# A change to a kernel

A Trainium2 kernel in raw Bass. Each change is traced through the code before it is run; then its result is given, and at the end why.

## The inputs

From the reference program:

~~~python
D_MODEL = 1024
BATCH = 1
SEQ = 1024
DEPTH = 1
DEC_BATCH = 1
DEC_SEQ = 32
PAST_LEN = 512
CHUNK = 64
D_PLE = 256
D_MIX = D_MODEL
D_A = D_MIX // 4
H_A = 4
GMLP_CHUNK = 128
D_B = D_MIX // 4
CONV_W = 3
D_C = D_MIX // 2
H_C = 4
DV_C = D_C // H_C
DK_C = DV_C // 2
GATE_RANK = 16
GATE_TAU = 16.0
D_FF = 2816
EPS = 1e-6
SPLIT_SIZES = (D_A, D_A, D_B, D_B, D_B, H_C * DK_C, H_C * DK_C, D_C, D_C, GATE_RANK)
P_TOT = sum(SPLIT_SIZES)
SPLIT_IDX = tuple(int(s) for s in np.cumsum(SPLIT_SIZES)[:-1])
kernel_name = "hybrid_streaming_gmlp_conv_gla_step"
_drawn_inputs = setup_inputs
def setup_inputs(seed: int = 0) -> dict:
    key = jax.random.key(seed)
    ks = jax.random.split(key, 32)
    def nrm(k, shape, scale=1.0):
        return jax.random.normal(k, shape, jnp.float32) * scale
    def gain(k, shape):
        return 1.0 + 0.05 * jax.random.normal(k, shape, jnp.float32)
    return {
        "x_prompt": nrm(ks[0], (BATCH, SEQ, D_MODEL)),
        "x_sample": nrm(ks[1], (DEC_BATCH, DEC_SEQ, D_MODEL)),
        "p_prompt": nrm(ks[2], (DEPTH, BATCH, SEQ, D_PLE)),
        "p_sample": nrm(ks[3], (DEPTH, DEC_BATCH, DEC_SEQ, D_PLE)),
        "state_conv": nrm(ks[4], (DEPTH, DEC_BATCH, CONV_W - 1, D_B)),
        "state_gla": nrm(ks[5], (DEPTH, DEC_BATCH, H_C, DK_C, DV_C), 0.5),
        "norm_ffn1": gain(ks[6], (DEPTH, D_MODEL)),
        "w_ffn1_gate": nrm(ks[7], (DEPTH, D_MODEL, D_FF), D_MODEL ** -0.5),
        "w_ffn1_up": nrm(ks[8], (DEPTH, D_MODEL, D_FF), D_MODEL ** -0.5),
        "w_ffn1_down": nrm(ks[9], (DEPTH, D_FF, D_MODEL), D_FF ** -0.5),
        "norm_mix": gain(ks[10], (DEPTH, D_MODEL)),
        "w_in": nrm(ks[11], (DEPTH, D_MODEL, P_TOT), D_MODEL ** -0.5),
        "w_s": nrm(ks[12], (DEPTH, H_A, GMLP_CHUNK, GMLP_CHUNK), GMLP_CHUNK ** -0.5),
        "b_s": 1.0 + 0.01 * jax.random.normal(ks[13], (DEPTH, H_A, GMLP_CHUNK), jnp.float32),
        "conv_w": nrm(ks[14], (DEPTH, CONV_W, D_B), CONV_W ** -0.5),
        "w_gate2": nrm(ks[15], (DEPTH, GATE_RANK, H_C * DK_C), GATE_RANK ** -0.5),
        "b_gate2": nrm(ks[16], (DEPTH, H_C * DK_C), 0.1),
        "gla_norm": gain(ks[17], (DEPTH, D_C)),
        "w_o": nrm(ks[18], (DEPTH, D_MIX, D_MODEL), D_MIX ** -0.5),
        "norm_ffn2": gain(ks[19], (DEPTH, D_MODEL)),
        "w_ffn2_gate": nrm(ks[20], (DEPTH, D_MODEL, D_FF), D_MODEL ** -0.5),
        "w_ffn2_up": nrm(ks[21], (DEPTH, D_MODEL, D_FF), D_MODEL ** -0.5),
        "w_ffn2_down": nrm(ks[22], (DEPTH, D_FF, D_MODEL), D_FF ** -0.5),
        "norm_ple": gain(ks[23], (DEPTH, D_MODEL)),
        "w_ple_gate": nrm(ks[24], (DEPTH, D_MODEL, D_MODEL), D_MODEL ** -0.5),
        "w_ple_proj": nrm(ks[25], (DEPTH, D_PLE, D_MODEL), D_PLE ** -0.5),
        "final_norm": gain(ks[26], (D_MODEL,)),
    }
def setup_inputs(seed=0):
    import zlib
    import numpy as np
    out = dict(_drawn_inputs(seed))
    spreads = {}
    factors = {'b_s': 8.0, 'gla_norm': 3.966, 'norm_ffn2': 3.879, 'norm_ple': 8.0}
    for name, (base, spread) in spreads.items():
        noise = np.random.default_rng([zlib.crc32(name.encode()), seed]).standard_normal(out[name].shape)
        drawn = base * np.exp(spread * noise) if base else spread * noise
        out[name] = __import__('jax').numpy.asarray(drawn.astype(out[name].dtype))
    for name, factor in factors.items():
        out[name] = (out[name] * factor).astype(out[name].dtype)
    return out
~~~

## The kernel

This version passes the check below. Parts that the changes do not touch are left out, as marked.

~~~python
from contextlib import ExitStack
import concourse.bass as bass
from concourse import mybir
P = 128
F32 = mybir.dt.float32
F32R = mybir.dt.float32r
ALU = mybir.AluOpType
ACT = mybir.ActivationFunctionType
def hybrid_trunk(nc, a, o):
    (y_prompt, y_sample, conv_prompt, gla_prompt, conv_sample, gla_sample, v_sample) = o
    depth, batch, seq, d_ple = a["p_prompt"].shape
    _, dec_batch, dec, d = a["x_sample"].shape[0:1] + a["x_sample"].shape[0:1] + a["x_sample"].shape[1:]
    assert depth == 1 and batch == 1 and dec_batch == 1
    ff = a["w_ffn1_gate"].shape[2]
    T = seq + dec
    KT = d // P
    FT = ff // P
    NB = 3
    TB = T // NB
# ... lines 20 to 34 left out
    PAIRS = FT // 2
    KP = KT // 2
    HT, TQ = T // 2, T // 4
# ... lines 38 to 43 left out
    UP_UNITS = 2 * PAIRS
    DOWN_UNITS = NQ * len(CHUNKS)
    UNITS = UP_UNITS + DOWN_UNITS
    assert UNITS % 2 == 0 and UP_UNITS % 2 == 0 and CHUNKS[-1][1] - CHUNKS[-1][0] < KP
    SET_A, SET_B = 0, 1
    uses = [0, 0]
    released = [[], []]
# ... lines 51 to 67 left out
    g_r = g_big[NTILE:] + [take((SET_B, SET_A)[i % 2]) for i in range(3)]
    u_r = u_big[NTILE:] + [take_unit(g) for g in g_r[1:]]
    g_wo = [take((SET_A, SET_B)[j % 2]) for j in range(KT)]
    u_wo = [take_unit(g) for g in g_wo]
    g_gate = [take(SET_A) for _ in range(KT)]
    g_proj = [take(SET_B, counted=False) for _ in range(KT)]
    FIN_TILES = [range(0, TB // P), range(TB // P, 2 * TB // P), range(2 * TB // P, NTILE + 1)]
# ... lines 75 to 81 left out
    N_MIX_IN = GL_ROWS // rank + heads + 2
    def used_up(n):
        return done[n - 2]
    FIRST_PRODUCTS = 8
    FIRST_RING = (0, 1, 2, 6)
# ... lines 87 to 97 stand in the diff
    DRAINS = 4 * UP_UNITS + NPROD * DOWN_UNITS
    def drained(u, n, i=0):
        f, local = u // UNITS, u % UNITS
        if local < UP_UNITS:
            return DRAINS * f + 4 * local + n - 2 + 8 * i
        return DRAINS * f + 4 * UP_UNITS + NPROD * (local - UP_UNITS) + n - 2
    def gated(k, n, i=0):
        return 3 * k + n + 1 + 3 * i
    X_OP_AT = ({}, {})
    order = [(idx, m) for idx in (0, 1, 7, 5, 2) for m in range(KP)] + [(4, None)]
    order += [(3, m) for m in range(KP)] + [(6, None)]
    for n, (idx, only) in enumerate(order):
        for m in range(KP) if only is None else (only,):
# ... lines 111 to 122 stand in the diff
        if m < KP - 1:
            return KP + (KP - 1) * late + m + 1
        return KP + 2 * (KP - 1) + late + 1
    ctx = ExitStack()
    with ctx:
# ... lines 128 to 153 left out
        SPARE = RING + NPROD * 2 * KP * P * 4
# ... lines 155 to 165 left out
        sr = at("sr", [P, 4, HT], F32, SPARE + P)
# ... lines 167 to 239 left out
        ps = ctx.enter_context(nc.psum_tensor("ps", [P, 8, 512], F32))
# ... lines 241 to 252 left out
        act_rd = sem("act_rd")
        dve_rd = sem("dve_rd")
        xop_hi = sem("xop_hi")
        xop_lo = sem("xop_lo")
# ... lines 257 to 260 left out
        t4_raw = sem("t4_raw")
# ... lines 262 to 270 left out
        log_set = sem("log_set")
# ... lines 272 to 277 left out
        free = [sem("free_a"), sem("free_b")]
# ... lines 279 to 293 left out
        sq_added = sem("sq_added")
# ... lines 295 to 297 left out
        r_set = sem("r_set")
# ... lines 299 to 396 left out
        def x_op_hi(f, idx):
            return op_hi[SLOT_OF[f][idx]]
        def x_op_lo(f, idx):
            return op_lo[SLOT_OF[f][idx]]
        def x_op_raw(f, idx):
            return op_raw[SLOT_OF[f][idx]]
        def chunk_of(u):
            return CHUNKS[(u % UNITS - UP_UNITS) // NQ]
        def pairs_of(u):
            if u % UNITS < UP_UNITS:
                return KP
            return chunk_of(u)[1] - chunk_of(u)[0]
        def last_of_chunk(u):
            n = u % UNITS
            return n == UP_UNITS - 1 or (n > UP_UNITS and (n - UP_UNITS) % NQ == NQ - 1 and n < UNITS - 1)
        def first_of_chunk(u):
            return u % UNITS >= UP_UNITS and (u % UNITS - UP_UNITS) % NQ == 0
        def up_before(u):
            return u // UNITS * UP_UNITS + u % UNITS
        def chunks_before(u):
            return u // UNITS * len(CHUNKS) + (u % UNITS - UP_UNITS) // NQ
        def over_token_tiles(eng, body):
            body(0, 0)
            body(0, 1)
            with eng.Fori(1, NTILE // 2) as p:
                body(p, 0)
# ... lines 423 to 431 stand in the diff
            return {1: r_sample, 2: r_sample_ffn, 3: ps[:, 3, TB:TB + dec]}[norm]
        def x_tokens(t):
            if t == NTILE:
                return xin_s[0:dec, :]
            return xin_a[:, t, :] if t < X_LOW else xin_b[:, t - X_LOW, :]
# ... lines 437 to 501 left out
        def _(sp):
            def load(n, src, dst=None):
                b = n % 2
                if n == 0:
                    sp.wait_ge(wop_lo, nth(NPROD, UNITS - 1, 0))
                elif n >= 2:
                    sp.wait_ge(w_lo, n - 1)
                if n == u_ple[0]:
                    sp.wait_ge(wop_lo, nth(NPROD, 2 * UNITS - 1, 0))
# ... lines 511 to 513 left out
            def load_up(u, w, cs, i=0):
                if not (isinstance(i, int) and u + 2 * i < 2):
                    sp.wait_ge(wop_lo, nth(NPROD, u - 1, 0, i))
                sp.dma_start(wpair[u % 2][:], column_tile(w, cs)).then_inc(wp_landed[u % 2], 16)
            def load_down(u, wd):
                sp.wait_ge(wop_lo, nth(NPROD, u - 1, 0))
# ... lines 520 to 667 left out
        def _(pool):
            def add_square(norm, j):
                pool.wait_ge(sq_set, KT * (norm - 1) + j + 1)
                if j > 1:
                    pool.wait_ge(sq_added, (KT - 1) * (norm - 1) + j - 1)
                pool.tensor_tensor(sum_of[norm][:], sum_of[norm][:], sq_of(norm, j)[:], ALU.add
                                   ).then_inc(sq_added, 1)
            def w_sums(u, i=0):
                npair = pairs_of(u)
                m = slice(0, npair)
                first = u % UNITS == 0
# ... lines 679 to 755 left out
            for c in range(2):
                pool.memset(zp[:, c, 0:2], 0.0)
                first = row_of["state_conv"] + c
# ... lines 759 to 792 left out
        def _(act):
            def split_hi(n, width=P):
# ... lines 795 to 797 left out
                if n == 0:
                    act.wait_ge(wop_lo, nth(NPROD, UNITS, 0))
                if n == u_ple[0]:
                    act.wait_ge(wop_lo, nth(NPROD, 2 * UNITS, 0))
                if width == rank:
                    act.activation(rank_parts(b, 0), rank_columns(b), ACT.Copy).then_inc(w_hi, 1)
                else:
                    act.activation(wh[b][:], staged(n)[:], ACT.Copy).then_inc(w_hi, 1)
# ... lines 806 to 815 left out
            def x_hi(norm, j):
                act.activation(xh_of(norm, j), x[:, j, :], ACT.Copy, scale=gain(norm, j)).then_inc(xg_hi, 1)
# ... lines 818 to 825 left out
            def first_norm_roots():
                act.wait_ge(x_sq, NTILE + 1)
                act.activation(rcol[:, 0:NTILE], ss[:, 0:NTILE], ACT.Sqrt, bias=eps[:], scale=1.0 / d)
                act.activation(rcol[0:dec, NTILE:NTILE + 1], ss[0:dec, NTILE:NTILE + 1], ACT.Sqrt,
                               bias=eps[0:dec], scale=1.0 / d).then_inc(rms_set, 1)
            def first_norm_copies():
                act.wait_ge(r_full, 1)
                act.activation(r[:, 0:seq].rearrange("p (b n) -> p b n", b=2), ps[:, 0:2, :], ACT.Copy)
                act.activation(r[:, seq:T], r_sample_of(0), ACT.Copy
                               ).then_inc(r_set, 1)
            def norm_log(norm):
                act.wait_ge(r_full, norm + 1)
                act.activation(r[:, seq:T], r_sample_of(norm), ACT.Ln, bias=eps[:])
                act.activation(r[:, 0:seq].rearrange("p (b n) -> p b n", b=2),
                               ps[:, r_banks(norm):r_banks(norm) + 2, :], ACT.Ln, bias=eps[:]).then_inc(log_set, 1)
            def norm_scale(norm):
                act.wait_ge(log_set, norm)
                act.activation(r[:], r[:], ACT.Exp, scale=-0.5).then_inc(r_set, 1)
            def w_op_hi(u, idx, i=0):
                npair = pairs_of(u)
                if idx in (0, 1, 6):
                    n, k = {0: (1, 1), 1: (1, 2), 6: (2, 2)}[idx]
                    wait_w_pair(act, u, n, i)
                    src = w_block(u, n, k, npair)
                else:
                    act.wait_ge(s_sum, nth(4, u, {3: 1, 2: 2, 4: 3, 5: 4}[idx], i))
                    src = wr_raw[idx][:, 0:npair]
                if u % UNITS > 0:
                    act.wait_ge(prod, made(u - 1, idx, i))
                act.activation(wr_hi[idx][:, 0:npair], src, ACT.Copy).then_inc(wop_hi, 1)
            def x_part_hi(f, idx, m):
                k, t = {0: (1, 1), 1: (2, 1), 5: (2, 2), 7: (1, 2)}[idx]
                act.activation(x_op_hi(f, idx)[:, m, :], x_block(k, t, m), ACT.Copy,
                               scale=gain(2 * f, 2 * m + k - 1)).then_inc(xop_hi, 1)
            def y12(f, m, idx):
                act.activation(x_op_raw(f, idx)[:, m, :], x_block(1, 2, m), ACT.Copy,
                               scale=gain(2 * f, 2 * m)).then_inc(y12_set, 1)
            def t1_hi(f, m, n):
                act.wait_ge(t1_raw, n)
                act.activation(x_op_hi(f, 3)[:, m, :], x_op_raw(f, 3)[:, m, :], ACT.Copy,
                               scale=gain(2 * f, 2 * m)).then_inc(xop_hi, 1)
            def t2_hi(f, m):
                act.wait_ge(t2_raw, KP * f + m + 1)
                act.activation(x_op_hi(f, 2)[:, m, :], x_op_raw(f, 2)[:, m, :], ACT.Copy
                               ).then_inc(xop_hi, 1)
            def t3_late_hi(m):
                act.wait_ge(t3_raw, t3_at(1, m, True))
                act.activation(x_op_hi(1, 4)[:, m, :], x_op_raw(1, 4)[:, m, :], ACT.Copy).then_inc(xop_hi, 1)
            def p_hi_round(g):
# ... lines 875 to 883 stand in the diff
            def silu(q):
                act.activation(sr[:, q, :], sr[:, q, :], ACT.Silu).then_inc(silu_set, 1)
            def h_part_hi(u, n):
                c = chunks_before(u)
                p0, p1 = chunk_of(u)
                f = u // UNITS
                act.wait_ge(hop_in[n], 16 * (c + 1))
                act.activation(x_op_hi(f, n)[:, 0:p1 - p0], x_op_raw(f, n)[:, KP - (p1 - p0):KP], ACT.Copy
                               ).then_inc(hop_hi, 1)
            def gate(f, it, i=0):
                u, k = UNITS * f + 2 * it, PAIRS * f + it
                act.wait_ge(h_set, 3 * (k - 1) + 1 + 3 * i)
                first_sum(u, 0, sr[:, 0, :], i)
# ... lines 897 to 899 left out
                first_sum(u, 2, sr[:, 1, :], i)
                act.wait_ge(g_set, gated(k, 1, i))
                silu(0)
                first_sum(u, 3, sr[:, 2, :], i)
# ... lines 904 to 912 left out
            def up(f, it, i=0, last=False):
# ... lines 914 to 920 left out
                act.wait_ge(dve_rd, drained(u - 1, 4, i))
# ... lines 922 to 939 left out
            def down(f, w):
# ... lines 941 to 943 left out
                for idx in (0, 1, 3, 2, 4, 5, 6):
# ... lines 945 to 954 left out
                    if 0 < before < NQ - 1 and idx in (1, 3):
                        act.wait_ge(dve_rd, drained(u, 0))
                        square(norm, 2 * (before - 1) + idx // 3)
                    if before == NQ - 1:
                        if idx == 0:
                            act.wait_ge(dve_rd, drained(u, 0))
# ... lines 961 to 971 left out
                        elif idx == 4:
                            split_hi(u_va[0] if f == 0 else u_ple[1])
                        elif idx == 5:
                            act.wait_ge(dve_rd, drained(u, 6))
                            x_hi(norm, KT - 2)
                            square(norm, KT - 2)
                        elif idx == 6:
                            act.wait_ge(dve_rd, drained(u, 7))
                            x_hi(norm, KT - 1)
                            square(norm, KT - 1)
            def ffn_rest(f):
# ... lines 983 to 985 left out
                    gate(f, 1, i)
                    up(f, 1, i)
                gate(f, PAIRS - 1)
                up(f, PAIRS - 1, last=True)
                for w in range(DOWN_UNITS):
# ... lines 991 to 997 stand in the diff
                    norm_scale(2)
                w_op_hi(u + 1, 3)
                w_op_hi(u + 1, 2)
                w_op_hi(u + 1, 4)
                act.wait_ge(g_set, gated(PAIRS * f, 1))
# ... lines 1003 to 1009 left out
            def first_hi(n):
                act.wait_ge(w0_landed[n // 2], 16)
                act.activation(wr_hi[FIRST_RING[n]][:], w_block(0, *FIRST_LEFT[n]), ACT.Copy).then_inc(wop_hi, 1)
            def first_copy(q, at_product, n, t):
                act.wait_ge(prod, at_product)
                act.activation(two(sr[:, q, :]), first_result(n, t), ACT.Copy).then_inc(act_rd, 1)
# ... lines 1016 to 1054 left out
            first_sum(1, 0, hq[:, 0, :])
            act.wait_ge(t3_raw, KP)
            act.activation(x_op_hi(0, 4)[:], x_op_raw(0, 4)[:], ACT.Copy).then_inc(xop_hi, 1)
            first_norm_roots()
            t1_hi(0, 0, 1)
            t1_hi(0, 1, 1)
            first_sum(1, 2, hq[:, 3, :])
            t1_hi(0, 2, 1)
            t1_hi(0, 3, 1)
# ... lines 1064 to 1070 stand in the diff
            for n, q in enumerate((0, 2, 1, 3)):
                act.wait_ge(g_set, n + 1)
                silu(q)
            w_op_hi(2, 3)
            w_op_hi(2, 2)
            w_op_hi(2, 4)
# ... lines 1077 to 1083 left out
            act.activation(w2_parts, w2[0:GL_ROWS, :], ACT.Copy).then_inc(w2_set, 1)
            act.wait_ge(free[g_gl[0]], released[g_gl[0]][g_gl[1]])
            act.activation(gl_parts, gl, ACT.Copy).then_inc(gl_set, 1)
# ... lines 1087 to 1110 left out
            def mixers(p, e, w=P):
                t = 2 * p + e
                first = isinstance(t, int) and t == 0
                if first:
                    act.wait_ge(zeroed, 3)
                    act.wait_ge(free[SET_B], released[SET_B][g_qkv[0][1]])
                    act.wait_ge(free[SET_A], released[SET_A][g_qkv[1][1]])
# ... lines 1118 to 1125 left out
                act.wait_ge(full[SET_A], g_big[0][1] + t)
                act.activation(wh[n % 2][:], wst[n % 2][:], ACT.Copy).then_inc(w_hi, 1)
# ... lines 1128 to 1130 left out
                act.activation(v_n[0:w, :], ps[0:w, 3, :], ACT.Copy).then_inc(v_n_set, 1)
# ... lines 1132 to 1168 left out
            def gate_silu(h):
                s, use = g_r[h]
                act.wait_ge(free[s], released[s][use])
                act.activation(r_gate[:], r_gate[:], ACT.Silu).then_inc(r_silu, 1)
            def y_part(k):
# ... lines 1174 to 1185 left out
                act.activation(xh[:, k, :], y_of(k), ACT.Copy).then_inc(y_hi, 1)
# ... lines 1187 to 1215 left out
            for j in range(KT):
# ... lines 1217 to 1236 left out
                act.wait_ge(free[s], released[s][use])
                if j == KT - 2:
                    x_part_hi(1, 0, KP - 1)
# ... lines 1240 to 1243 left out
                if m == 0:
                    act.wait_ge(y_lo, KT)
                if m < KP - 1:
                    x_part_hi(1, 0, m)
                x_part_hi(1, 1, m)
# ... lines 1249 to 1265 stand in the diff
                if j == 0:
                    p_hi_round(0)
                    p_hi_round(1)
                    act.wait_ge(p_in, 48)
                    act.activation(wph[:, :, 0:P], wpst[:, :, 0:P], ACT.Copy).then_inc(wp_hi, 1)
# ... lines 1271 to 1273 left out
                elif j < KT - 1:
                    split_hi(u_ple[j + 1])
                if j == 0:
                    act.activation(wph[:, :, P:d], wpst[:, :, P:d], ACT.Copy).then_inc(wp_hi, 1)
                if j < KT - 1:
                    act.wait_ge(free[SET_A], released[SET_A][g_gate[j][1]])
# ... lines 1280 to 1282 left out
            def last_sigmoid(blk):
                cs = slice(blk * TB, blk * TB + TB)
# ... lines 1285 to 1313 left out
        def _(dve):
            def split_lo(n, width=P):
                b = n % 2
                dve.wait_ge(w_hi, n + 1)
                if width == rank:
                    dve.tensor_tensor(rank_parts(b, 1), rank_columns(b), rank_parts(b, 0).bitcast(F32),
                                      ALU.subtract).then_inc(w_lo, 1)
# ... lines 1321 to 1337 left out
            def add_square(norm, j):
                dve.wait_ge(sq_set, KT * (norm - 1) + j + 1)
                if j > 1:
                    dve.wait_ge(sq_added, (KT - 1) * (norm - 1) + j - 1)
                dve.tensor_tensor(sum_of[norm][:], sum_of[norm][:], sq_of(norm, j)[:], ALU.add
                                  ).then_inc(sq_added, 1)
            def w_op_lo(u, idx, i=0):
                npair = pairs_of(u)
                m = slice(0, npair)
                dve.wait_ge(wop_hi, nth(NPROD, u, HI_AT[idx], i))
                if idx in (0, 1, 6):
                    n, k = {0: (1, 1), 1: (1, 2), 6: (2, 2)}[idx]
                    src = w_block(u, n, k, npair)
                else:
                    if idx in (2, 3):
                        dve.wait_ge(s_sum, nth(4, u, 4 if idx == 2 else 2, i))
                    src = wr_raw[idx][:, m]
                dve.tensor_tensor(wr_lo[idx][:, m], src, wr_hi[idx][:, m].bitcast(F32), ALU.subtract
                                  ).then_inc(wop_lo, 1)
            def w_sum(u, n, i=0):
# ... lines 1358 to 1364 left out
                elif n == 2:
                    dve.wait_ge(s_sum, nth(4, u, 1, i))
                    dve.tensor_tensor(wr_raw[2][:, m], wr_raw[3][:, m], w_block(u, 1, 1, npair), ALU.subtract
                                      ).then_inc(s_sum, 1)
                elif n == 3:
                    dve.wait_ge(prod, made(u - 1, 4, i))
                    dve.tensor_tensor(wr_raw[4][:, m], w_block(u, 1, 1, npair), w_block(u, 2, 1, npair),
                                      ALU.subtract).then_inc(s_sum, 1)
                else:
                    dve.wait_ge(prod, made(u - 1, 5, i))
                    dve.wait_ge(s_sum, nth(4, u, 2, i))
                    dve.tensor_tensor(wr_raw[5][:, m], w_block(u, 1, 2, npair), wr_raw[2][:, m], ALU.subtract
                                      ).then_inc(s_sum, 1)
            def x_part_lo(f, idx, m):
                k, t = {0: (1, 1), 1: (2, 1), 5: (2, 2), 7: (1, 2)}[idx]
                dve.wait_ge(xop_hi, X_OP_AT[f][idx, m])
                dve.scalar_tensor_tensor(x_op_lo(f, idx)[:, m, :], x_block(k, t, m),
                                         gain(2 * f, 2 * m + k - 1), x_op_hi(f, idx)[:, m, :].bitcast(F32),
                                         ALU.mult, ALU.subtract).then_inc(xop_lo, 1)
            def t1_sum(f, m0, m1):
                dve.tensor_tensor(x_op_raw(f, 3)[:, m0:m1, :], x_block(1, 2)[:, m0:m1], x_block(1, 1)[:, m0:m1],
                                  ALU.subtract).then_inc(t1_raw, 1)
            def t3_sum(f, m):
                dve.wait_ge(y12_set, t3_at(f, m))
                dve.scalar_tensor_tensor(x_op_raw(f, 4 if f == 0 else 2)[:, m, :], x_block(2, 2, m),
                                         gain(2 * f, 2 * m + 1), x_op_raw(f, 2)[:, m, :],
                                         ALU.mult, ALU.subtract).then_inc(t3_raw, 1)
            def t3_late_sum(m):
                dve.wait_ge(y12_set, t3_at(1, m, True))
                dve.scalar_tensor_tensor(x_op_raw(1, 4)[:, m, :], x_block(2, 2, m), gain(2, 2 * m + 1),
                                         x_op_raw(1, 4)[:, m, :], ALU.mult, ALU.subtract).then_inc(t3_raw, 1)
            def t2_sum(f, m):
                dve.wait_ge(t3_raw, t3_at(f, m))
                dve.scalar_tensor_tensor(x_op_raw(f, 2)[:, m, :], x_block(1, 1, m), gain(2 * f, 2 * m),
                                         x_op_raw(f, 4 if f == 0 else 2)[:, m, :], ALU.mult, ALU.add
                                         ).then_inc(t2_raw, 1)
            def t2_lo(f, m):
                dve.wait_ge(xop_hi, X_OP_AT[f][2, m])
                dve.tensor_tensor(x_op_lo(f, 2)[:, m, :], x_op_raw(f, 2)[:, m, :],
                                  x_op_hi(f, 2)[:, m, :].bitcast(F32), ALU.subtract).then_inc(xop_lo, 1)
            def t1_lo(f, m):
                dve.wait_ge(xop_hi, X_OP_AT[f][3, m])
                dve.scalar_tensor_tensor(x_op_lo(f, 3)[:, m, :], x_op_raw(f, 3)[:, m, :], gain(2 * f, 2 * m),
                                         x_op_hi(f, 3)[:, m, :].bitcast(F32), ALU.mult, ALU.subtract
                                         ).then_inc(xop_lo, 1)
            def t3_late_lo(m):
                dve.wait_ge(xop_hi, X_OP_AT[1][4, m])
                dve.tensor_tensor(x_op_lo(1, 4)[:, m, :], x_op_raw(1, 4)[:, m, :],
                                  x_op_hi(1, 4)[:, m, :].bitcast(F32), ALU.subtract).then_inc(xop_lo, 1)
            def t4_pieces(f, m0, m1):
                if f == 0:
                    dve.wait_ge(prod, FIRST_PRODUCTS - 1)
                for m in range(m0, m1):
                    dve.wait_ge(xop_hi, X_OP_AT[f][2, m])
# ... lines 1419 to 1438 stand in the diff
                dve.tensor_tensor(sr[:, q, :], sr[:, q, :], r_of(q), ALU.mult).then_inc(g_set, 1)
            def gate_last(u, i=0):
                dve.wait_ge(prod, made(u, 6, i))
                dve.tensor_tensor(two(sr[:, 3, :]), product_of(u, 6), two(r_of(3)), ALU.mult
                                  ).then_inc(dve_rd, 1)
            def silu_scaled(k, n, q, i=0):
                dve.wait_ge(silu_set, 4 * k + n + 4 * i)
                dve.tensor_tensor(sr[:, q, :], sr[:, q, :], r_of(q), ALU.mult).then_inc(sr_set, 1)
            def h_product(u, k, n, slot, q, i=0):
                dve.wait_ge(dve_rd, drained(u, n, i))
                dve.wait_ge(sr_set, 4 * k + n + 4 * i)
                dve.tensor_tensor(hq[:, slot, :], hq[:, slot, :], sr[:, q, :], ALU.mult).then_inc(h_set, 1)
            def h_part_lo(u, n):
# ... lines 1452 to 1456 left out
                dve.tensor_tensor(x_op_lo(f, n)[:, low], x_op_raw(f, n)[:, low],
                                  x_op_hi(f, n)[:, 0:p1 - p0].bitcast(F32), ALU.subtract).then_inc(hop_lo, 1)
# ... lines 1459 to 1507 left out
            def h_sums(k, i=0):
                dve.wait_ge(h_set, 3 * k + 3 + 3 * i)
                dve.tensor_tensor(hq[:, 4, :], hq[:, 5, :], hq[:, 3, :], ALU.subtract).then_inc(t_set, 1)
                dve.wait_ge(t_set, 4 * k + 1 + 4 * i)
                dve.tensor_tensor(hq[:, 2, :], hq[:, 4, :], hq[:, 0, :], ALU.add).then_inc(t_set, 1)
                dve.tensor_tensor(hq[:, 3, :], hq[:, 3, :], hq[:, 0, :], ALU.subtract).then_inc(t_set, 1)
            def h_last(u, k, i=0):
                dve.wait_ge(prod, made(u, 6, i))
                dve.wait_ge(sr_set, 4 * k + 4 + 4 * i)
                dve.tensor_tensor(two(hq[:, 1, :]), product_of(u, 6), two(sr[:, 3, :]), ALU.mult
                                  ).then_inc(dve_rd, 1)
            def h_last_sum(u, k, i=0):
                dve.wait_ge(dve_rd, drained(u, 4, i))
                dve.wait_ge(t_set, 4 * k + 2 + 4 * i)
                dve.tensor_tensor(hq[:, 6, :], hq[:, 1, :], hq[:, 2, :], ALU.subtract).then_inc(t_set, 1)
# ... lines 1523 to 1547 left out
            def add_product(u, idx):
# ... lines 1549 to 1554 left out
                dve.scalar_tensor_tensor(acc_, product_of(u, idx), 0.5, acc_, ALU.mult, ALU.add
                                         ).then_inc(dve_rd, 1)
# ... lines 1557 to 1599 left out
            def down(f, w):
# ... lines 1601 to 1610 left out
                for idx in range(NPROD):
# ... lines 1612 to 1626 left out
                    if last:
# ... lines 1628 to 1630 left out
                        elif idx == 2:
                            x_lo(norm, 0)
                            x_lo(norm, 1)
                        elif idx == 3:
                            split_lo(*((u_gl, rank) if f == 0 else (u_ple[0],)))
                        elif idx in (4, 5):
                            x_lo(norm, idx - 2)
                if last:
# ... lines 1639 to 1642 left out
                    add_square(norm, KT - 2)
                    add_square(norm, KT - 1)
                elif w == DOWN_UNITS - 3:
                    add_square(norm, 1)
                elif w == DOWN_UNITS - 2:
                    add_square(norm, 2)
                    add_square(norm, 3)
# ... lines 1650 to 1660 stand in the diff
                gate_scaled(u, 2, 2)
                gate_scaled(u, 3, 1)
                w_op_lo(u + 1, 2)
                w_op_lo(u + 1, 5)
                gate_last(u)
# ... lines 1666 to 1678 left out
            def first_lo(n):
                dve.wait_ge(wop_hi, n + 1)
                ring = FIRST_RING[n]
                dve.tensor_tensor(wr_lo[ring][:], w_block(0, *FIRST_LEFT[n]), wr_hi[ring][:].bitcast(F32),
                                  ALU.subtract).then_inc(wop_lo, 1)
            def first_copy(q, at_product, n, t):
                dve.wait_ge(prod, at_product)
                dve.tensor_copy(two(sr[:, q, :]), first_result(n, t)).then_inc(dve_rd, 1)
            def first_scaled(q):
                dve.tensor_tensor(sr[:, q, :], sr[:, q, :], r_of(q), ALU.mult).then_inc(g_set, 1)
# ... lines 1689 to 1734 left out
            dve.wait_ge(xop_hi, X_OP_AT[0][4, 0])
            dve.tensor_tensor(x_op_lo(0, 4)[:], x_op_raw(0, 4)[:], x_op_hi(0, 4)[:].bitcast(F32), ALU.subtract
                              ).then_inc(xop_lo, 1)
            first_norm_inverse()
            t4_pieces(0, KP // 2, KP)
# ... lines 1740 to 1746 stand in the diff
            dve.wait_ge(act_rd, 2)
# ... lines 1748 to 1754 stand in the diff
            w_sum(2, 1)
            w_sum(2, 2)
            w_op_lo(2, 3)
            silu_scaled(0, 1, 0)
            h_product(1, 0, 1, 0, 0)
            w_sum(2, 3)
            w_op_lo(2, 4)
            second_sum(1, 1, 5, hq[:, 3, :])
# ... lines 1763 to 1779 left out
            def keep(use, slot):
                src = result(use)
                dve.tensor_tensor(blocks(mix[:, slot, :]), src, blocks(r[:]), ALU.mult
                                  ).then_inc(free[use[0]], 1)
            split_lo(u_va[1])
            dve.wait_ge(r_set, 2)
            s, use = g_gl
            dve.wait_ge(full[s], use + 1)
            dve.tensor_tensor(blocks(gl), banks(s)[0:GL_ROWS], blocks(r[0:GL_ROWS]), ALU.mult
                              ).then_inc(free[s], 1)
# ... lines 1790 to 1798 left out
            def z_min(c):
                s, use = g_z[c]
                dve.wait_ge(z_abs, c + 1)
                dve.tensor_scalar(blocks(mix[:, K_ + c, :]), banks(s),
                                  cols[:, row_of["b_gate2"] + c:row_of["b_gate2"] + c + 1], 0.0,
                                  ALU.add, ALU.min).then_inc(free[s], 1)
# ... lines 1805 to 1812 left out
            for c in range(NPAIR):
                s, use = g_z[c]
                dve.wait_ge(z_log, c + 1)
                dve.wait_ge(free[s], released[s][use])
# ... lines 1817 to 1822 left out
            for c in range(NPAIR):
                dve.wait_ge(e_r, 2 * c + 1)
                src = result(g_qkv[c])
                dve.scalar_tensor_tensor(blocks(mix[:, Q_ + c, :]), src, float(dk) ** -0.5,
                                         blocks(mix[:, Q_ + c, :]), ALU.mult, ALU.mult
                                         ).then_inc(free[g_qkv[c][0]], 1)
                split_lo(u_qkv[3 + c])
            for c in range(NPAIR):
# ... lines 1831 to 1833 left out
                dve.tensor_tensor(blocks(mix[:, K_ + c, :]), src, blocks(mix[:, K_ + c, :]), ALU.mult
                                  ).then_inc(free[s], 1)
                dve.wait_ge(free[s], released[s][use])
# ... lines 1837 to 1849 left out
            def mixers(p, e, w=P):
                t = 2 * p + e
                first = isinstance(t, int) and t == 0
# ... lines 1853 to 1921 left out
            def scale_r(h):
# ... lines 1923 to 1927 left out
                dve.tensor_tensor(blocks(r_gate[:]), src, blocks(r[:]), ALU.mult
                                  ).then_inc(free[g_r[h][0]], 1)
# ... lines 1930 to 1977 left out
            for j in range(KT):
# ... lines 1979 to 1997 left out
                src = result(g_wo[j])
                dve.tensor_tensor(blocks(x[:, j, :]), src, blocks(x[:, j, :]), ALU.add
                                  ).then_inc(free[g_wo[j][0]], 1)
                if j == KT - 2:
                    dve.wait_ge(free[g_wo[j][0]], released[g_wo[j][0]][g_wo[j][1]])
                    x_part_lo(1, 0, KP - 1)
# ... lines 2004 to 2006 left out
                dve.wait_ge(free[g_wo[j][0]], released[g_wo[j][0]][g_wo[j][1]])
                dve.wait_ge(free[g_wo[j - 1][0]], released[g_wo[j - 1][0]][g_wo[j - 1][1]])
                if m < KP - 1:
                    x_part_lo(1, 0, m)
                else:
                    for k in range(KP // 2, KP):
                        t1_lo(1, k)
                x_part_lo(1, 1, m)
# ... lines 2015 to 2031 stand in the diff
                w = min(4 * P, T - 4 * P * g)
                cs = slice(4 * P * g, 4 * P * g + w)
                dve.wait_ge(p_hi, g + 1)
                dve.tensor_tensor(hp_lo[:, :, cs], p_ps(g)[:, :, 0:w], hp_hi[:, :, cs].bitcast(F32), ALU.subtract
                                  ).then_inc(p_lo, 1)
            def wp_part_lo(n, cs):
                dve.wait_ge(wp_hi, n + 1)
                dve.tensor_tensor(wpl[:, :, cs], wpst[:, :, cs], wph[:, :, cs].bitcast(F32), ALU.subtract
                                  ).then_inc(wp_lo, 1)
            for j in range(KT):
                if j == 0:
# ... lines 2043 to 2047 left out
                    dve.wait_ge(r_set, 4)
                elif j < KT - 1:
# ... lines 2050 to 2055 left out
                dve.tensor_tensor(blocks(tg[:]), src, blocks(r[:]), ALU.mult).then_inc(free[SET_A], 1)
# ... lines 2057 to 2106 left out
        def _(pe):
            def wait_free(s, use):
                if use > 0:
                    pe.wait_ge(free[s], released[s][use - 1])
                else:
                    pe.wait_ge(dve_rd, drained(UNITS - 1, 6))
# ... lines 2113 to 2119 left out
            def project(n, s, ready=None, hooks={}, norm=1, tell_used=False):
                pe.wait_ge(w_lo, n + 1)
                b = n % 2
                for k in range(KT):
                    if ready is not None:
                        pe.wait_ge(ready[0], ready[1] + k + 1)
# ... lines 2126 to 2142 left out
            def norm_means(norm):
                pe.wait_ge(sq_added, (KT - 1) * norm)
                pe.matmul(r_sample_of(norm), ones[:], sum_of[norm][:, seq:T], start=True, stop=True)
                means(sum_of[norm], r_banks(norm)).then_inc(r_full, 1)
# ... lines 2147 to 2152 left out
            def product(u, idx, i=0, ready=False, beside={}):
                f = u // UNITS
                npair = pairs_of(u)
                out = bank_of(u, idx)
                xh_, xl_ = x_op_hi(f, idx), x_op_lo(f, idx)
                pe.wait_ge(wop_lo, nth(NPROD, u, LO_AT[idx], i))
                for m in range(npair):
                    if ready:
                        pe.wait_ge(xop_lo, X_OP_AT[f][idx, m])
                    for w_, x_, n in ((wr_hi, xh_, m), (wr_hi, xl_, KP - npair + m), (wr_lo, xh_, m)):
                        for h in range(2):
                            last = pe.matmul(ps[:, out + h, 0:TQ], w_[idx][:, m, :],
                                             x_[:, n, h * TQ:h * TQ + TQ],
                                             start=idx in (0, 1, 3) and m == 0 and w_ is wr_hi and x_ is xh_,
                                             stop=m == npair - 1 and w_ is wr_lo,
                                             skip_group_check=idx not in (0, 1, 3))
                    if m == npair - 1:
                        last.then_inc(prod, 1)
                    if m in beside:
# ... lines 2172 to 2206 stand in the diff
                out = (0, 0, 4, 4, 0, 0, 2, 2)[n]
                ring, xh_, xl_ = FIRST_RING[left], x_op_hi(0, right), x_op_lo(0, right)
                pe.wait_ge(wop_lo, left + 1)
                for m in range(KP):
                    pe.wait_ge(xop_lo, X_OP_AT[0][right, m])
# ... lines 2212 to 2221 left out
            def first_unit():
# ... lines 2223 to 2227 left out
                pe.wait_ge(act_rd, 1)
# ... lines 2229 to 2233 left out
            def second_unit():
                product(1, 0)
                pe.wait_ge(act_rd, 2)
                product(1, 1)
                pe.wait_ge(act_rd, nth(3, 1, 1))
                product(1, 2, ready=True)
                pe.wait_ge(dve_rd, 2)
                first_norm_spread()
                pe.wait_ge(act_rd, nth(3, 1, 2))
                product(1, 4, ready=True)
                pe.wait_ge(r_set, 1)
                product(1, 3, ready=True)
                pe.wait_ge(act_rd, nth(3, 1, 3))
                product(1, 5)
                pe.wait_ge(dve_rd, drained(1, 2))
                product(1, 6, ready=True)
            def down_unit(f, w):
                u = UNITS * f + UP_UNITS + w
                for idx in range(NPROD):
                    if idx == 0:
                        pe.wait_ge(dve_rd, drained(u - 2, 4 if w < 2 else 7))
                    elif idx == 1:
                        pe.wait_ge(dve_rd, drained(u - 1, 1 if w == 0 else 2))
                    elif idx == 3:
                        pe.wait_ge(dve_rd, drained(u - 1, 3 if w == 0 else 6))
                    else:
                        pe.wait_ge(dve_rd, drained(u, {2: 1, 4: 3, 5: 4, 6: 5}[idx]))
                    if first_of_chunk(u):
                        pe.wait_ge(hop_lo, NPROD * chunks_before(u) + idx + 1)
                    product(u, idx)
            def ffn(f):
                u = UNITS * f
                if f == 0:
# ... lines 2267 to 2274 stand in the diff
                up_unit(u + UP_UNITS - 2)
                up_unit(u + UP_UNITS - 1)
                for w in range(DOWN_UNITS):
                    down_unit(f, w)
            def x_tile(t):
# ... lines 2280 to 2285 left out
                w = P if t < NTILE else dec
# ... lines 2287 to 2332 left out
            pe.wait_ge(r_set, 2)
# ... lines 2334 to 2340 left out
            def mixers(p, e, w=P):
                t = 2 * p + e
                first = isinstance(t, int) and t == 0
# ... lines 2344 to 2353 left out
                def attention():
                    pe.wait_ge(st_q_set, t + 1)
                    if first:
                        pe.wait_ge(free[SET_B], released[SET_B][g_qkv[6][1]])
# ... lines 2358 to 2520 left out
def kernel(**inputs):
# ... lines 2522 to 2532 left out
    _, batch, dec, _ = inputs["p_sample"].shape
# ... lines 2534 to 2542 left out
~~~

## The check

Each version is built for the chip and then run in the instruction-level simulator with its race detector on. The run must end, and the outputs must be finite and agree with the reference within bounds. A version can fail by a data race, a semaphore race, a deadlock, NaN or inf, wrong values, a read of memory that it has not written, or a refusal by the build. The simulator fills memory that was never written with NaN and refuses most reads of bytes that still belong to an earlier tile.

## Change 1, to the kernel above

~~~diff
--- before.py
+++ after.py
@@ -87,11 +87,16 @@
     FIRST_LEFT = ((1, 1), (1, 2), (2, 1), (2, 2))
     FIRST_LAST = {0: 5, 1: 6, 2: 7, 3: 4, 4: 4, 5: 4, 6: 8}
     LESS = {NPROD: NPROD - 4, 3: 1, 4: 4}
+    ENTRY_AT = (0, 1, 3, 2, 5, 4, 7)
     def made(u, idx, i=0):
         if u == 0:
             return FIRST_LAST[idx]
         if u == 1 and isinstance(i, int):
             idx = {3: 4, 4: 3}.get(idx, idx)
+        if u == UNITS and isinstance(i, int):
+            idx = ENTRY_AT[idx]
+        if u == UNITS + 1 and idx == 0 and isinstance(i, int):
+            idx = -1
         return NPROD * (u - 1) + FIRST_PRODUCTS + idx + 1 + 2 * NPROD * i
     def nth(per_unit, u, n, i=0):
         return per_unit * u + n - LESS[per_unit] + 2 * per_unit * i
@@ -111,12 +116,10 @@
             X_OP_AT[0][idx, m] = n + 1
     X_OPS_1 = len(order)
     order = [(idx, m) for m in range(KP - 1) for idx in (0, 1, 2)]
-    order += [(0, KP - 1)] + [(3, m) for m in range(KP)] + [(1, KP - 1), (2, KP - 1)]
-    order += [(4, m) for m in range(KP)] + [(5, m) for m in range(KP)]
+    order += [(0, KP - 1)] + [(3, m) for m in range(KP)] + [(1, KP - 1), (5, 0), (5, 1), (2, KP - 1)]
+    order += [(5, m) for m in range(2, KP)] + [(4, m) for m in range(KP)] + [(6, m) for m in range(KP)]
     for n, key in enumerate(order):
         X_OP_AT[1][key] = X_OPS_1 + n + 1
-    for m in range(KP):
-        X_OP_AT[1][6, m] = X_OPS_1 + len(order) + 1
     def t3_at(f, m, late=False):
         if f == 0:
             return m + 1
@@ -423,9 +426,9 @@
                 body(p, 1)
             body(NTILE // 2, 0, dec)
         r_sample = ps[:, SETS[SET_A], TB:TB + dec]
-        r_sample_ffn = ps[:, 4, TB:TB + dec]
+        r_sample_ffn = ps[:, 2, TB:TB + dec]
         def r_banks(norm):
-            return 0 if norm == 0 else 6
+            return {0: 0, 1: 6, 2: 4, 3: 6}[norm]
         def r_sample_of(norm):
             if norm == 0:
                 return ps[:, 2, TB:TB + dec]
@@ -875,9 +878,12 @@
                 w = min(4 * P, T - 4 * P * g)
                 act.wait_ge(p_full, g + 1)
                 act.activation(hp_hi[:, :, 4 * P * g:4 * P * g + w], p_ps(g)[:, :, 0:w], ACT.Copy).then_inc(p_hi, 1)
-            def t4_hi(f):
-                act.wait_ge(t4_raw, (KP + 1) * (f + 1))
-                act.activation(x_op_hi(f, 6)[:], x_op_raw(f, 6)[:], ACT.Copy).then_inc(xop_hi, 1)
+            def t4_hi_whole():
+                act.wait_ge(t4_raw, KP + 1)
+                act.activation(x_op_hi(0, 6)[:], x_op_raw(0, 6)[:], ACT.Copy).then_inc(xop_hi, 1)
+            def t4_hi(m):
+                act.wait_ge(t4_raw, 2 * KP + 1 + m + 1)
+                act.activation(x_op_hi(1, 6)[:, m, :], x_op_raw(1, 6)[:, m, :], ACT.Copy).then_inc(xop_hi, 1)
             def first_sum(u, idx, dst, i=0):
                 act.wait_ge(prod, made(u, idx, i))
                 act.activation(two(dst), product_of(u, idx), ACT.Copy).then_inc(act_rd, 1)
@@ -991,7 +997,8 @@
                     down(f, w)
             def first_gate_end(f):
                 u = UNITS * f
-                w_op_hi(u + 1, 0)
+                if f == 0:
+                    w_op_hi(u + 1, 0)
                 w_op_hi(u + 1, 1)
                 if f > 0:
                     norm_log(2)
@@ -1064,7 +1071,7 @@
             first_norm_copies()
             w_op_hi(1, 5)
             w_op_hi(1, 6)
-            t4_hi(0)
+            t4_hi_whole()
             first_sum(1, 3, hq[:, 5, :])
             w_op_hi(2, 0)
             w_op_hi(2, 1)
@@ -1249,17 +1256,22 @@
                 if m < KP - 1:
                     y12(1, m, 2)
                 square(2, j)
+                if m == KP - 1:
+                    first_sum(UNITS, 0, sr[:, 0, :])
+                    x_part_hi(1, 5, 0)
+                    x_part_hi(1, 5, 1)
                 t2_hi(1, m)
-            first_sum(UNITS, 0, sr[:, 0, :])
+            x_part_hi(1, 5, 2)
+            x_part_hi(1, 5, 3)
+            first_sum(UNITS, 3, sr[:, 2, :])
             for m in range(KP):
                 t3_late_hi(m)
-            for m in range(KP):
-                x_part_hi(1, 5, m)
             first_sum(UNITS, 2, sr[:, 1, :])
-            first_sum(UNITS, 3, sr[:, 2, :])
             act.wait_ge(sq_added, (KT - 1) * 2)
             w_op_hi(UNITS, 6)
-            t4_hi(1)
+            w_op_hi(UNITS + 1, 0)
+            for m in range(KP):
+                t4_hi(m)
             first_gate_end(1)
             ffn_rest(1)
             for j in range(KT):
@@ -1419,20 +1431,30 @@
                     dve.scalar_tensor_tensor(x_op_raw(f, 6)[:, m, :], x_block(2, 1, m), gain(2 * f, 2 * m + 1),
                                              x_op_hi(f, 2)[:, m, :].bitcast(F32), ALU.mult, ALU.subtract
                                              ).then_inc(t4_raw, 1)
-            def t4_sum(f):
-                dve.wait_ge(t4_raw, (KP + 1) * f + KP)
-                dve.wait_ge(xop_lo, X_OP_AT[f][2, KP - 1])
-                dve.tensor_tensor(x_op_raw(f, 6)[:], x_op_raw(f, 6)[:], x_op_lo(f, 2)[:].bitcast(F32),
+            def t4_sum_whole():
+                dve.wait_ge(t4_raw, KP)
+                dve.wait_ge(xop_lo, X_OP_AT[0][2, KP - 1])
+                dve.tensor_tensor(x_op_raw(0, 6)[:], x_op_raw(0, 6)[:], x_op_lo(0, 2)[:].bitcast(F32),
                                   ALU.subtract).then_inc(t4_raw, 1)
-            def t4_lo(f):
-                dve.wait_ge(xop_hi, X_OP_AT[f][6, 0])
-                dve.tensor_tensor(x_op_lo(f, 6)[:], x_op_raw(f, 6)[:], x_op_hi(f, 6)[:].bitcast(F32),
+            def t4_lo_whole():
+                dve.wait_ge(xop_hi, X_OP_AT[0][6, 0])
+                dve.tensor_tensor(x_op_lo(0, 6)[:], x_op_raw(0, 6)[:], x_op_hi(0, 6)[:].bitcast(F32),
                                   ALU.subtract).then_inc(xop_lo, 1)
+            def t4_sum(m):
+                dve.wait_ge(t4_raw, KP + 1 + m + 1)
+                dve.wait_ge(xop_lo, X_OP_AT[1][2, m])
+                dve.tensor_tensor(x_op_raw(1, 6)[:, m, :], x_op_raw(1, 6)[:, m, :],
+                                  x_op_lo(1, 2)[:, m, :].bitcast(F32), ALU.subtract).then_inc(t4_raw, 1)
+            def t4_lo(m):
+                dve.wait_ge(xop_hi, X_OP_AT[1][6, m])
+                dve.tensor_tensor(x_op_lo(1, 6)[:, m, :], x_op_raw(1, 6)[:, m, :],
+                                  x_op_hi(1, 6)[:, m, :].bitcast(F32), ALU.subtract).then_inc(xop_lo, 1)
             def r_of(q):
                 return r[:, 0:HT] if q in (0, 3) else r[:, HT:T]
             def second_sum(u, v, idx, first, i=0):
                 dve.wait_ge(prod, made(u, idx, i))
-                dve.wait_ge(act_rd, nth(3, v, {1: 1, 5: 2, 4: 3}[idx], i))
+                copied = {1: 1, 4: 2, 5: 3} if u == UNITS else {1: 1, 5: 2, 4: 3}
+                dve.wait_ge(act_rd, nth(3, v, copied[idx], i))
                 dve.tensor_tensor(two(first), product_of(u, idx), two(first), ALU.add).then_inc(dve_rd, 1)
             def gate_scaled(u, n, q, i=0):
                 dve.wait_ge(dve_rd, drained(u, n, i))
@@ -1650,11 +1672,15 @@
             def first_gate_end(f):
                 u, v, k = UNITS * f, UP_UNITS * f, PAIRS * f
                 second_sum(u, v, 4, sr[:, 2, :])
-                t4_lo(f)
-                w_op_lo(u + 1, 0)
+                second_sum(u, v, 5, sr[:, 1, :])
+                t4_sum(0)
+                t4_sum(1)
+                for m in range(KP):
+                    t4_lo(m)
+                    if m < KP - 2:
+                        t4_sum(m + 2)
                 w_op_lo(u + 1, 1)
                 w_op_lo(u + 1, 3)
-                second_sum(u, v, 5, sr[:, 1, :])
                 w_op_lo(u + 1, 4)
                 dve.wait_ge(r_set, 2 * f + 1)
                 gate_scaled(u, 1, 0)
@@ -1740,7 +1766,7 @@
             for m in range(KP):
                 t1_lo(0, m)
             second_sum(1, 1, 1, hq[:, 0, :])
-            t4_sum(0)
+            t4_sum_whole()
             w_op_lo(1, 5)
             w_op_lo(1, 6)
             dve.wait_ge(r_set, 1)
@@ -1748,7 +1774,7 @@
             dve.wait_ge(dve_rd, 2)
             for q in (0, 2, 1, 3):
                 first_scaled(q)
-            t4_lo(0)
+            t4_lo_whole()
             second_sum(1, 1, 4, hq[:, 5, :])
             w_op_lo(2, 0)
             w_op_lo(2, 1)
@@ -2015,17 +2041,21 @@
                 t3_sum(1, m)
                 t2_sum(1, m)
                 if m == KP - 1:
-                    t3_late_sum(m)
+                    x_part_lo(1, 5, 0)
+                    x_part_lo(1, 5, 1)
                 t2_lo(1, m)
-                add_square(2, j)
+                if m < KP - 1:
+                    add_square(2, j)
+            x_part_lo(1, 5, 2)
+            x_part_lo(1, 5, 3)
+            t3_late_sum(KP - 1)
             for m in range(KP):
                 t3_late_lo(m)
-            for m in range(KP):
-                x_part_lo(1, 5, m)
             second_sum(UNITS, UP_UNITS, 1, sr[:, 0, :])
+            add_square(2, KT - 1)
+            w_op_lo(UNITS, 6)
+            w_op_lo(UNITS + 1, 0)
             t4_pieces(1, 0, KP)
-            t4_sum(1)
-            w_op_lo(UNITS, 6)
             first_gate_end(1)
             ffn_rest(1)
             def p_lo_round(g):
@@ -2172,35 +2202,42 @@
                         beside[m]()
             def up_unit(u, i=0):
                 v = up_before(u)
-                f = u // UNITS
-                local = u % UNITS
-                first = local == 0
-                if local > 1:
-                    pe.wait_ge(dve_rd, drained(u - 2, 4, i))
-                elif not first:
-                    pe.wait_ge(r_set, 2 * f + 1)
-                else:
-                    pe.wait_ge(free[SET_A], released[SET_A][g_wo[-2][1]])
-                product(u, 0, i, first)
-                if not first:
-                    pe.wait_ge(dve_rd, drained(u - 1, 1, i))
-                else:
-                    pe.wait_ge(free[SET_B], released[SET_B][g_wo[-1][1]])
-                product(u, 1, i, first)
+                pe.wait_ge(dve_rd, drained(u - 2, 4, i))
+                product(u, 0, i)
+                pe.wait_ge(dve_rd, drained(u - 1, 1, i))
+                product(u, 1, i)
+                up_unit_end(u, v, i)
+            def up_unit_end(u, v, i=0):
                 pe.wait_ge(act_rd, nth(3, v, 1, i))
-                product(u, 2, i, first)
-                if not first:
-                    pe.wait_ge(dve_rd, drained(u - 1, 3, i))
-                product(u, 3, i, first)
+                product(u, 2, i)
+                pe.wait_ge(dve_rd, drained(u - 1, 3, i))
+                product(u, 3, i)
                 pe.wait_ge(act_rd, nth(3, v, 2, i))
-                product(u, 4, i, first)
-                if first:
-                    pe.wait_ge(dve_rd, drained(u, 1))
-                    norm_means(2)
+                product(u, 4, i)
                 pe.wait_ge(act_rd, nth(3, v, 3, i))
-                product(u, 5, i, first)
+                product(u, 5, i)
                 pe.wait_ge(dve_rd, drained(u, 2, i))
-                product(u, 6, i, first)
+                product(u, 6, i)
+            def entry_units():
+                u, v = UNITS, UP_UNITS
+                pe.wait_ge(free[SET_A], released[SET_A][g_wo[-2][1]])
+                product(u, 0, ready=True)
+                pe.wait_ge(free[SET_B], released[SET_B][g_wo[-1][1]])
+                product(u, 1, ready=True)
+                product(u, 3, ready=True)
+                pe.wait_ge(act_rd, nth(3, v, 1))
+                product(u, 2, ready=True)
+                pe.wait_ge(act_rd, nth(3, v, 2))
+                product(u, 5, ready=True)
+                pe.wait_ge(act_rd, nth(3, v, 3))
+                product(u, 4, ready=True)
+                product(u + 1, 0)
+                pe.wait_ge(dve_rd, drained(u, 3))
+                norm_means(2)
+                product(u, 6, ready=True)
+                pe.wait_ge(log_set, 2)
+                product(u + 1, 1)
+                up_unit_end(u + 1, v + 1)
             def first_product(n, beside={}):
                 left = (0, 1, 2, 3)[n % 4]
                 right = (0, 1, 0, 1, 7, 5, 7, 5)[n]
@@ -2267,8 +2304,7 @@
                     first_unit()
                     second_unit()
                 else:
-                    up_unit(u)
-                    up_unit(u + 1)
+                    entry_units()
                 with pe.Fori(0, PAIRS - 2) as i:
                     up_unit(u + 2, i)
                     up_unit(u + 3, i)
~~~

### Trace

Step 1. Hunks in order.
- `ENTRY_AT` and `made`: `prod` thresholds for UNITS and for UNITS+1 index 0.
- `X_OP_AT[1]`: `xop_hi`/`xop_lo` order; index 6 becomes four pieces.
- `r_sample_ffn` moves from bank 4 to 2; `r_banks(2)` from 6 to 4.
- ACT: `t4_hi` split; `w_op_hi(UNITS + 1, 0)` moved; `first_sum` order 0,3,2; index-5 parts earlier.
- DVE: `t4_sum`/`t4_lo` per m; `copied` map; `second_sum` 5 earlier; `t3_late_sum(KP - 1)`, `add_square(2, KT - 1)` and `w_op_lo(UNITS + 1, 0)` moved.
- PE: `up_unit` simplified; `entry_units` issues 0,1,3,2,5,4,(u+1,0),means,6,(u+1,1).

Step 2. Does `made` match PE? Let B = 7*UNITS. The formula `NPROD * (u - 1) + FIRST_PRODUCTS + idx + 1` gives UNITS position 0 = B+2. Products 0,1,3,2,5,4 finish at B+2..B+7. `ENTRY_AT` maps 3 to 2, 2 to 3, 5 to 4 and 4 to 5: agreement. (UNITS+1, 0) with idx = -1 gives B+8, product 6 with 7 gives B+9, and (UNITS+1, 1) gives B+10. All agree. With a register i, index 0 of UNITS+1 would give B+9, which is merely later.

Step 3. Operand counts. ACT's last w_o trip issues hi (1,3), (5,0), (5,1), (2,3), then (5,2), (5,3), 4 x4, 6 x4. DVE's lo order is the same: `x_part_lo(1, 5, 0)`, `(1, 5, 1)`, `t2_lo(1, m)`, 5.2, 5.3, late 4s, then `t4_lo`. The table matches both.

Step 4. `t4_raw`. f=0 leaves 5 (four pieces and the whole sum). f=1 pieces give 6..9; `t4_sum(m)` waits KP+1+m+1 = 6+m. Sums give 10..13, and `t4_hi(m)` waits 10+m. At m=0, 2 and 3 the interleave works: sums 0 and 1 come first, then lo 0, sum 2, lo 1, sum 3, lo 2, lo 3. No count is short.

Step 5. Accumulation. Products 0,2,4,6 look like one accumulator and 3,5 another, from `start=idx in (0, 1, 3)` and the waits. ACT copies 0, 3, 2, so `act_rd` is 1, 2, 3. PE waits 1 before product 2, 2 before product 5 and 3 before product 4. DVE's `{1: 1, 4: 2, 5: 3}` pairs 4 with sr 2 (copy of 3) and 5 with sr 1 (copy of 2). DVE drain order stays 1,4,5,last. Product 6 follows `drained(u, 3)`, which includes drain 2. The values hold.

Step 6. Do the norm banks meet a live product? `bank_of` is left out. The old waits place product 1 of UNITS in 4-5, 3/5 in 2-3 and UNITS+1's product 0 in 6-7. New means in 2 and 4-5 wait `drained(u, 3)`, which covers drains 1 and 3. Product (UNITS+1, 1) waits `log_set` 2; ScalarE is strict FIFO, and the sample Ln precedes the instruction that increments. Under that inferred layout this is clean.

Step 7. Deadlock? ACT's `first_sum(UNITS, 0)` needs xop_lo of 0, done by `x_part_lo(1, 0, KP - 1)` in trip j=6. DVE needs hi (5,0) only after ACT's copy. PE's (UNITS+1, 0) needs `w_op_lo(UNITS + 1, 0)`, which DVE issues before any wait on product 4. ACT's `sq_added` 14 is met by `add_square(2, KT - 1)`, whose own threshold is 7+6=13. `r_full` 3 needs second sums 4 and 5. No cycle appears.

Step 8. Moved raw data. `t3_late_sum(3)` remains the last `t3_raw` increment, KP+2*3+2, because nothing else increments between. Index-5 hi now follows `first_sum(UNITS, 0)`, therefore follows all w_o products on PE, whose matmuls complete in program order. `sq_of` placement is left out; `x_part_lo(1, 5, 0)` now precedes the last square add, and its overlap cannot be settled.

Step 9. Who writes the weight ring of UNITS+1 while UNITS runs in the new order? `wr_raw` appears to share `wr_lo`: `SPARE = RING + NPROD * 2 * KP * P * 4` has room for hi and lo only, and `w_op_lo` of 2 waits `s_sum` 4, after the last reader of `wr_raw[2]`. Also `dve.wait_ge(prod, made(u - 1, 4, i))` precedes the write of `wr_raw[4]`, and 5 likewise waits `made(u - 1, 5, i)`. These waits make sense only if PE reads those bytes.

Step 10. What guards `wr_raw[2]`? In `w_sum` n == 2, the sole wait is `s_sum` 1, the sum that writes `wr_raw[3]`. Its guard must be at least product 3 of the previous unit. In normal order product 3 follows product 2, so 3 implies 2. Unit 1 keeps 2 ahead of both 4 and 3, so the rule survives there. At UNITS the new order puts 3 (B+4) before 2 (B+5). A threshold `made(UNITS, 3)` is now B+4 and says nothing about product 2, whose four `wr_lo[2]` blocks are still to be read.

Step 11. Which engine makes UNITS+1's sums? DVE's printed `first_gate_end` has no `w_sum(u + 1, ..)`, so Pool's `w_sums` does. Its prod waits are left out. If they mirror `w_sum`, Pool writes `wr_raw[2]` after B+4 while `product(u, 2, ready=True)` reads the same bytes. No printed line orders the pair: PE's waits on `act_rd` 1 and xop_lo hold PE only, and Pool receives nothing from product 2. Had Pool waited on `made(u - 1, 2)`, the new value B+5 would close it.

Step 12. Other ring indices. ACT's `w_op_hi(UNITS + 1, k)` waits its own `made(UNITS, k)`, and lo follows hi, so each is individually guarded. For raw 4 then 5, the thresholds B+7 and B+6 are each named by their own wait. Only index 2 leaned on an implied order.

Step 13. Weighing. Counts, sums, means and progress close on printed lines. The exposed place is the overwrite of `wr_raw[2]` for UNITS+1, formerly covered because product 3 came after 2. The Pool wait is unseen, so this stays a probability. The forecast is a data race between Pool's weight sum and PE's reordered product 2; otherwise the version should pass.

Verdict before the run: it fails with a data race (chance of passing: 47 in 100).

### Result

The version passed the check. It also gave the right result on a Trainium2 chip.

## Why change 1 passed

A near version failed with a data race:

~~~text
PsumBankConflict: PSUM bank conflict (core 0): DVE READ(ps) and the earlier PE WRITE(ps) both use PSUM bank 2, partitions 0-31, and nothing orders them: the earlier instruction is PE instruction #8321 and engine DVE is only synchronized with PE instructions through #8296.
Prior Instruction I-11160 :  PE Matmult wait:S[sq_added]>=14 out=[dt.float32@ps_set+1376:[[4096, 128], [1, 32]]] in=[dt.float32@r_57_set+1024:[[1056, 128], [1, 32]], dt.float32@ones_50_set:[[128, 128], [1, 128]]] start_tensor_calc=True stop_tensor_calc=True tile_size=(128, 128) tile_position=(0, 0) 
[cut]
~~~

From that version to this one:

~~~diff
--- before.py
+++ after.py
@@ -1673,4 +1673,5 @@
                 u, v, k = UNITS * f, UP_UNITS * f, PAIRS * f
                 second_sum(u, v, 4, sr[:, 2, :])
+                second_sum(u, v, 5, sr[:, 1, :])
                 t4_sum(0)
                 t4_sum(1)
@@ -1680,5 +1681,4 @@
                         t4_sum(m + 2)
                 w_op_lo(u + 1, 1)
-                second_sum(u, v, 5, sr[:, 1, :])
                 w_op_lo(u + 1, 3)
                 w_op_lo(u + 1, 4)
@@ -2233,7 +2233,6 @@
                 product(u, 4, ready=True)
                 product(u + 1, 0)
-                pe.wait_ge(dve_rd, drained(u, 1))
+                pe.wait_ge(dve_rd, drained(u, 3))
                 norm_means(2)
-                pe.wait_ge(dve_rd, drained(u, 2))
                 product(u, 6, ready=True)
                 pe.wait_ge(log_set, 2)
~~~

The fragile place is the norm mean placed inside a unit still being drained. `r_sample_ffn = ps[:, 2, TB:TB + dec]` puts it in bank 2: the message's offset 1376 is 2*512 + 352, and TB is 352. The waits suggest that product 5 of UNITS also lies there, since `bank_of` is not printed.

In the near version the only `dve_rd` count that PE waited for before `norm_means(2)` was `drained(u, 1)`, the sum of product 1; the `sq_added` wait in the message counts square adds, the last of which DVE issues before sums 4 and 5. Neither later sum had to be finished. The run reports a DVE read and PE's earlier mean write in bank 2, unordered. The read is likely `second_sum(u, v, 5, sr[:, 1, :])`; the message does not name it.

This version waits for `drained(u, 3)`. DVE issues sums 1, 4 and 5 in that order, and each increments `dve_rd` on completion, so the third count covers all three reads. It also covers the removed `drained(u, 2)` wait before product 6.

Moving sum 5 ahead of the t4 work lets that count arrive earlier. With the new wait the old place would likely be slower, not unsafe (not run).

After the means, `pe.wait_ge(log_set, 2)` holds product 1 of UNITS+1 until ACT has read them. The rule that any two engines must be kept apart per bank and quadrant, whatever the columns, is the Trainium skill's PSUM page; the message agrees.

The trace in hindsight. Step 11 went wrong. It turned "If they mirror `w_sum`" into a forecast, and added "Pool receives nothing from product 2" although no printed line shows which `prod` count Pool waits for. The same step stated that a wait on `made(u - 1, 2)` would close the hazard, so it had a question, not a finding.

Step 10 read DVE's `w_sum` correctly: its n == 2 branch has no `prod` wait of its own and leans on the guard of n == 1, whose lines are left out. From "Its guard must be at least product 3" it went on to assume that this guard names product 3 alone, so that product 2 was covered only by implication. The printed `ENTRY_AT = (0, 1, 3, 2, 5, 4, 7)` shows the alternative: every guard that names its own product is renumbered with the new PE order, product 2 to B+5. The printed guards on `made(u - 1, 4, i)`, `made(u - 1, 5, i)` and `made(u - 1, idx, i)` are of that kind. Whether the unprinted guard, in DVE's n == 1 branch or in Pool's `w_sums`, also names product 2 cannot be read here, so step 12's "Only index 2 leaned on an implied order" was a guess about Pool stated as a fact.

The passing version shows no such race in the simulator. Step 6 did reach the real risk and closed it with `drained(u, 3)`, though from an inferred bank layout. The recounted thresholds in steps 2, 4, 7 and 8 hold.

To carry over. When a reduction's output is moved into a PSUM bank used by products still being drained, check that its wait counts the last read of that bank by another engine, in that engine's own issue order. An overwrite suspected only by analogy with another engine's guard stays a question.
